# A change to a kernel

A Trainium2 kernel in Tile. Each change is traced through the code before it is run; then its result is given, and at the end why.

## The inputs

From the reference program:

~~~python
D_MODEL = 1024
BATCH = 1
SEQ = 512
DEPTH = 1
D_FF = 2816
RMS_EPS = 1e-6
N_DIR = 2
D_HYENA = 512
HYENA_ORDER = 2
HYENA_BANDS = 16
HYENA_EMB = 2 * HYENA_BANDS + 1
HYENA_FFN = 64
HYENA_MIN_DECAY = abs(math.log(1e-2)) / 1.5
HYENA_MAX_DECAY = abs(math.log(1e-2)) / 0.3
FILTER_EPS = 1e-6
D_RWKV = 512
RWKV_HEAD = 64
RWKV_HEADS = D_RWKV // RWKV_HEAD
DECAY_LORA = 64
AAA_LORA = 64
GATE_LORA = 160
GN_EPS = 64e-5
N_HY_IN = 3 * D_HYENA
N_RW_IN = 3 * D_RWKV + N_DIR * (DECAY_LORA + AAA_LORA) + GATE_LORA
N_GATE = 2 * D_MODEL
N_IN = N_HY_IN + N_RW_IN + N_GATE
DEPTH_2 = 2
N_A = DEPTH_2 // 2
N_B = DEPTH_2 - N_A
A_HEADS = 8
A_QK_DIM = D_MODEL // 2 // A_HEADS
A_V_DIM = D_MODEL // A_HEADS
A_QK_W = A_HEADS * A_QK_DIM
A_V_W = A_HEADS * A_V_DIM
A_IN_WIDTH = 2 * A_QK_W + A_V_W + 2 * A_HEADS + A_V_W
A_CHUNK = 128
B_HEADS = 8
B_Q_LORA = 384
B_KV_LORA = 256
B_NOPE = 128
B_ROPE = 64
B_V = 128
B_QBLOCK = 128
ROPE_THETA = 10000.0
D_FF_2 = 4 * D_MODEL
EPS = 1e-6
def setup_inputs(seed=0):
    out = dict(first_inputs(seed))
    for name, value in second_inputs(seed + 1).items():
        if name != "x":
            out[name + "_2"] = value
    return out
def setup_inputs(seed=0):
    import zlib
    import numpy as np
    out = dict(_drawn_inputs(seed))
    spreads = {}
    factors = {'rw_w2': 3.657,
     'rw_k_k': 5.124,
     'rw_k_a': 3.487,
     'rw_ln_w': 4.85,
     'rw_ln_b': 8.0,
     'ffn2_norm': 3.066,
     'norm_g_2': 3.071,
     'a_head_g_2': 8.0,
     'kv_ada_b_2': 3.66,
     'kv_norm_g_2': 8.0,
     'kv_latent_g_2': 8.0,
     'b_q_latent_g_2': 8.0}
    for name, (base, spread) in spreads.items():
        noise = np.random.default_rng([zlib.crc32(name.encode()), seed]).standard_normal(out[name].shape)
        drawn = base * np.exp(spread * noise) if base else spread * noise
        out[name] = __import__('jax').numpy.asarray(drawn.astype(out[name].dtype))
    for name, factor in factors.items():
        out[name] = (out[name] * factor).astype(out[name].dtype)
    return out
~~~

## The kernel

This version passes the check below. Parts that the changes do not touch are left out, as marked.

~~~python
import itertools
import math
from contextlib import ExitStack
import numpy as np
import concourse.bacc as bacc
import concourse.bass as bass
import concourse.tile as tile
from concourse import mybir
from concourse.bass_utils import run_bass_kernel_spmd
F32 = mybir.dt.float32
F32R = mybir.dt.float32r
I32 = mybir.dt.int32
AF = mybir.ActivationFunctionType
ALU = mybir.AluOpType
AX = mybir.AxisListType
PSUM = bass.MemoryType.PSUM
DRAM = bass.MemoryType.DRAM
EXP_HALF = math.exp(-0.5)
TWO_PI = 2.0 * math.pi
EVEN_ODD = np.concatenate([np.arange(0, 512, 2), np.arange(1, 512, 2)])
HALVES = (slice(0, 256), slice(256, 512))
_VECS = [
# ... lines 23 to 27 left out
_COL = {}
# ... lines 29 to 32 left out
N_COLS = _n
_CST = [
# ... lines 35 to 37 left out
_CS = {}
# ... lines 39 to 42 left out
N_CST = _n
N_EARLY = _CS["inv"]
def _columns(v):
    v = np.asarray(v).reshape(-1)
    pad = -len(v) % 128
    if pad:
        v = np.concatenate([v, np.zeros(pad, v.dtype)])
    return v.reshape(-1, 128).T
def _pad_cols(w, n):
    return np.concatenate([w, np.zeros(w.shape[:-1] + (n - w.shape[-1],), w.dtype)], axis=-1)
def _blocks(w):
    k, m = w.shape
    return np.ascontiguousarray(w.reshape(k // 128, 128, m // 128, 128).transpose(2, 1, 0, 3))
def _flat(w):
    b = _blocks(w)
    return np.ascontiguousarray(b.transpose(1, 0, 2, 3).reshape(128, -1, 128))
def _wide(w):
    k, m = w.shape
    return np.ascontiguousarray(w.reshape(k // 256, 2, 128, m // 512, 512).transpose(3, 0, 2, 1, 4))
def _constants():
    c = np.zeros((128, N_CST), np.float64)
    def put(name, v):
        v = np.asarray(v)
        c[: v.shape[0], _CS[name]: _CS[name] + v.shape[1]] = v
    i = np.arange(128)
    put("ident", np.eye(128))
    put("blk", (i[:, None] // 64 == i[None] // 64))
    same = i[:, None] // 64 == i[None] // 64
    put("tri", np.concatenate([
        same & (i[:, None] <= i[None]), same & (i[:, None] >= i[None])], 1))
    s, t = i[:, None] % 64, np.arange(64)[None]
    sign = np.where(i[:, None] < 64, -1.0, 1.0)
    put("mab", np.concatenate([sign * (s < t), sign * (s > t)], 1))
    put("mrb", np.concatenate([s <= t, s >= t], 1))
    put("i64", s == t)
    put("negt", -(EVEN_ODD / 511.0).reshape(4, 128).T)
    put("inv", np.tile((10000.0 ** (-np.arange(32) / 32.0))[:, None], (4, 1)))
    put("sgn", np.where(i // 32 % 2 == 0, -1.0, 1.0)[:, None])
    put("cmask", i[:, None] <= i[None])
    put("cneg", np.where(i[None] <= i[:, None], 0.0, -1e30))
    f, n = np.arange(256)[None], EVEN_ODD[:, None]
    half = TWO_PI * (f + 0.5) * (n + 0.5) / 1024.0
# ... lines 85 to 94 left out
def _arrays(p):
# ... lines 96 to 134 left out
    a["b_out"] = _blocks(f["b_w_out_2"][0])
    a["mlp1"] = np.stack([_blocks(w) for w in f["mlp_w1_2"]])
    a["mlp2"] = np.stack([_blocks(w) for w in f["mlp_w2_2"]])
    a["ada"] = np.concatenate([
# ... lines 139 to 151 left out
class _Pool:
    def __init__(s, K, name, side):
        s.K = K
        s.cm = K.tc.tile_pool(name=name, bufs=1, side=side, reuse_waits="tile")
        s.pool = s.cm.__enter__()
    def t(s, tag, bufs=1, dt=F32, shape=(128, 512)):
        s.K.n += 1
        return s.pool.tile(list(shape), dt, name=f"{tag}{s.K.n}", tag=tag, bufs=bufs)
    def pair(s, tag, bufs=1):
        t = s.t(tag, bufs, F32R, (128, 2, 512))
        return t[:, 0, :], t[:, 1, :]
    def load(s, tag, bufs, src, rows=128):
        t = s.t(tag, bufs)
        s.K.nc.sync.dma_start(t[0:rows, :], src)
        return t
    def close(s):
        s.cm.__exit__(None, None, None)
def _run(steps):
    for _ in steps:
        pass
def _step(side, n):
    for _ in range(n):
        next(side, None)
class _Kernel:
    NRAW, NW, NHOLD, NMM, NSM = 3, 3, 5, 4, 4
    def __init__(s, tc, nc, a, ctx):
        s.tc, s.nc, s.a, s.n = tc, nc, a, 0
        s.cp = ctx.enter_context(tc.tile_pool(name="const", bufs=1))
        s.pp = ctx.enter_context(tc.tile_pool(name="ps", bufs=1, space=PSUM))
        s.dp = ctx.enter_context(tc.tile_pool(name="dr", bufs=1, space=DRAM))
# ... lines 182 to 190 left out
    def mm(s):
        s.n += 1
        return s.pp.tile([128, 512], F32, name=f"mm{s.n}", tag="mm", bufs=s.NMM)
    def sm(s):
        s.n += 1
        return s.pp.tile([128, 512], F32, name=f"sm{s.n}", tag="sm", bufs=s.NSM)
    def const(s, shape, dt=F32):
        s.n += 1
        return s.cp.tile(list(shape), dt, name=f"c{s.n}")
    def dram(s, shape, dt=F32):
        s.n += 1
        return s.dp.tile(list(shape), dt, name=f"d{s.n}")
    def pool(s, name, side="left"):
        return _Pool(s, name, side)
    def col(s, name, k=0):
        o = _COL[name] + k
        return s.cols[:, o:o + 1]
    def cs(s, name, lo=0, hi=None):
        w, o, c = dict(_CST)[name], _CS[name], s.cst
        if o >= N_EARLY:
            o, c = o - N_EARLY, s.cst2
        return c[:, o + lo:o + (w if hi is None else hi)]
    def late(s, X):
        s.cst2 = X.t("cst2", shape=(128, N_CST - N_EARLY))
        s.nc.scalar.dma_start(s.cst2[:, :], s.a["cst"][:, N_EARLY:])
    def wload(s, ap, hold=False):
        nc = s.nc
        k = ap.shape[1]
        raw = s.wp.t("wr", s.NRAW, F32, (128, 8, 128))
        hi, lo = [(s.hp if hold else s.wp).t(n, s.NHOLD if hold else s.NW, F32R, (128, 8, 128)) for n in ("wh", "wl")]
        nc.sync.dma_start(raw[:, 0:k, :], ap)
        nc.scalar.copy(hi[:, 0:k, :], raw[:, 0:k, :])
        nc.vector.tensor_tensor(lo[:, 0:k, :], raw[:, 0:k, :], hi[:, 0:k, :].bitcast(F32), ALU.subtract)
        return hi, lo
    def split(s, src, pair, scale=None):
        nc = s.nc
        hi, lo = pair
        if scale is None:
            nc.scalar.copy(hi, src)
            nc.vector.tensor_tensor(lo, src, hi.bitcast(F32), ALU.subtract)
        else:
            nc.scalar.activation(hi, src, AF.Copy, scale=scale)
            nc.vector.scalar_tensor_tensor(lo, src, scale, hi.bitcast(F32), ALU.mult, ALU.subtract)
        return pair
    def mac(s, ps, w, x, start, stop):
        nc = s.nc
        (whi, wlo), (xhi, xlo) = w, x
        nc.tensor.matmul(ps, whi, xhi, start=start, stop=False)
        nc.tensor.matmul(ps, whi, xlo, start=False, stop=False)
        nc.tensor.matmul(ps, wlo, xhi, start=False, stop=stop)
    def linear(s, ps, ap, xs):
        n = ap.shape[1]
        parts = -(-n // 8)
        step = -(-n // parts)
        ws = [s.wload(ap[:, i:min(i + step, n)]) for i in range(0, n, step)]
        for k in range(n):
            hi, lo = ws[k // step]
            s.mac(ps, (hi[:, k % step, :], lo[:, k % step, :]), xs[k], k == 0, k == n - 1)
    def columns(s, blocks, xs, put):
        for m, ap in enumerate(blocks):
            ps = s.mm()
            s.linear(ps[:, :], ap, xs)
            put(m, slice(0, 512), ps[:, :])
    def weights(s):
        s.n += 1
        s.gp = s.pool(f"xg{s.n}", "right")
        s.xg, s.rg = [s.gp.pair("xg", 8) for _ in range(8)], s.gp.t("rg")
        s.wp = s.pool(f"w{s.n}", "right")
    def unweights(s):
        s.wp.close()
        s.gp.close()
    def hold(s, side="right"):
        s.n += 1
        s.hp = s.pool(f"hold{s.n}", side)
    def unhold(s):
        s.hp.close()
    def project(s, blocks, xs, put, then):
        ws = []
        for ts in HALVES:
            for m, ap in enumerate(blocks):
                if len(ws) == m:
                    ws.append(s.wload(ap, m < s.NHOLD))
                ps, (hi, lo) = s.mm(), ws[m]
                for k in range(len(xs)):
                    s.mac(ps[:, ts], (hi[:, k, :], lo[:, k, :]), [z[:, ts] for z in xs[k]], k == 0, k == len(xs) - 1)
                put(m, ts, ps[:, ts])
            then(ts)
    def lead(s, blocks, xs, hold=True, between=None):
        ws = [s.wload(ap, hold) for ap in blocks]
        ps = [s.mm() if hold and i < s.NMM else s.sm() for i in range(len(blocks))]
        for ts in HALVES:
            for k in range(len(xs)):
                for (hi, lo), p in zip(ws, ps):
                    s.mac(p[:, ts], (hi[:, k, :], lo[:, k, :]), [z[:, ts] for z in xs[k]], k == 0, k == len(xs) - 1)
            if between and ts == HALVES[0]:
                between()
        return ps
    def flat(s, ap):
        n, w = ap.shape[1], None
        for i in range(n):
            if i % 8 == 0:
                w = s.wload(ap[:, i:min(i + 8, n)])
            yield w[0][:, i % 8, :], w[1][:, i % 8, :]
    def wide(s, ap, xs):
        nc = s.nc
        kc = ap.shape[1]
        for n in range(ap.shape[0]):
            ps = [s.mm() for _ in range(4)]
            for i in range(kc):
                whi, wlo = [w.rearrange("p a b -> p (a b)").rearrange("p (k m) -> p k m", k=2) for w in s.wload(
                    ap[n, i].rearrange("p k (a b) -> p (k a) b", a=4))]
                for j in range(2):
                    k = 2 * i + j
                    for t in range(4):
                        ts = slice(128 * t, 128 * t + 128)
                        s.mac(ps[t][:, :], (xs[k][0][:, ts], xs[k][1][:, ts]), (whi[:, j, :], wlo[:, j, :]),
                              k == 0, k == 2 * kc - 1)
            for t in range(4):
                yield n, t, ps[t]
    def rstd(s, P, acc, n, eps=0, ones=None, tag="rs"):
        nc = s.nc
        ps = s.sm()
        nc.tensor.matmul(ps[:, :], s.ones[:, :] if ones is None else ones, acc[:, :], start=True, stop=True)
        r = P.t(tag)
        nc.scalar.activation(r[:, :], ps[:, :], AF.Sqrt, scale=1.0 / n, bias=s.eps[:, eps:eps + 1])
        nc.vector.reciprocal(r[:, :], r[:, :])
        return r
    def sumsq(s, P, acc, src, tag="sq"):
        nc = s.nc
        sq = P.t(tag, 2)
        nc.scalar.activation(sq[:, :], src, AF.Square)
        if acc is not None:
            nc.gpsimd.tensor_tensor(sq[:, :], acc[:, :], sq[:, :], ALU.add)
        return sq
    def squares(s, P, xs, ts, n, out):
        nc, acc = s.nc, [None, None]
        for k, x in enumerate(xs):
            q, eng = k % 2, (nc.vector, nc.gpsimd)[k % 2]
            sq = P.t("sa" if acc[q] is None else "sq", 4, shape=(128, 256))
# ... lines 330 to 335 left out
        ps = s.sm()
        acc = [t for t in acc if t is not None]
        for i, t in enumerate(acc):
            nc.tensor.matmul(ps[:, 0:256], s.ones[:, :], t[:, :], start=i == 0, stop=i == len(acc) - 1)
        nc.scalar.activation(out, ps[:, 0:256], AF.Sqrt, scale=1.0 / n, bias=s.eps[:, 0:1])
        nc.vector.reciprocal(out, out)
    def prep(s, P, x, gname):
        def half(ts):
            for k in range(8):
                s.split(x[k][:, ts], [z[:, ts] for z in s.xg[k]], s.col(gname, k))
            _run(s.squares(P, x, ts, 1024, s.rg[:, ts]))
        return half
    def normed(s, P, x, gname):
        nc, rs = s.nc, s.rg
        def half(ts):
            _run(s.squares(P, x, ts, 1024, rs[:, ts]))
            for k in range(8):
                t = P.t("g2", 3, shape=(128, 256))
                nc.vector.scalar_tensor_tensor(t[:, :], x[k][:, ts], s.col(gname, k), rs[:, ts], ALU.mult, ALU.mult)
                s.split(t[:, :], [z[:, ts] for z in s.xg[k]])
        return half
    def shifted(s, P, x, rs, mods, ts):
        nc = s.nc
        for k in range(8):
            t = P.t("g2", 3, shape=(128, 256))
            sc, sh = mods[0][:, k:k + 1], mods[1][:, k:k + 1]
            hi, lo = [z[:, ts] for z in s.xg[k]]
            nc.vector.scalar_tensor_tensor(t[:, :], x[k][:, ts], sc, rs[:, ts], ALU.mult, ALU.mult)
            nc.scalar.activation(hi, t[:, :], AF.Identity, bias=sh)
            nc.vector.scalar_tensor_tensor(lo, t[:, :], sh, hi.bitcast(F32), ALU.add, ALU.subtract)
    def modulated(s, P, x, mods):
        rs = P.t("rs", 2)
        def half(ts):
            _run(s.squares(P, x, ts, 1024, rs[:, ts]))
            s.shifted(P, x, rs, mods, ts)
        return rs, half
    def residual(s, P, x, y, gcol, ts):
        nc = s.nc
        rs = P.t("rs", 2)
        _run(s.squares(P, y, ts, 1024, rs[:, ts]))
        for k in range(8):
            t = P.t("g2", 3, shape=(128, 256))
            nc.vector.scalar_tensor_tensor(t[:, :], y[k][:, ts], gcol[:, k:k + 1], rs[:, ts], ALU.mult, ALU.mult)
            (nc.vector, nc.gpsimd)[k % 3 == 0].tensor_tensor(x[k][:, ts], x[k][:, ts], t[:, :], ALU.add)
    def mlp(s, X, x, l, gcol, follow, beside=None):
        nc, a = s.nc, s.a
        hs = s.xg
        first = s.lead([a["mlp1"][l, f] for f in range(5)], hs)
        s.unhold()
        P = s.pool(f"mlp{l}")
        y = [P.t("y", 8) for _ in range(8)]
        side = iter(beside() if beside else ())
        for q in range(4):
            h = []
            for f in range(8 * q, 8 * q + 8):
                if f < len(first):
                    ps = first[f]
                else:
                    ps = s.sm() if f == len(first) else s.mm()
                    s.linear(ps[:, :], a["mlp1"][l, f], hs)
                t = P.t("r", 3)
                nc.scalar.activation(t[:, :], ps[:, :], AF.Relu)
                nc.gpsimd.tensor_tensor(t[:, :], t[:, :], t[:, :], ALU.mult)
                h.append(s.split(t[:, :], P.pair("h", 8)))
                _step(side, 2 if f > 7 else 0)
            def put(m, ts, ps):
                if q == 0:
                    nc.scalar.copy(y[m][:, ts], ps)
                else:
                    nc.vector.tensor_tensor(y[m][:, ts], y[m][:, ts], ps, ALU.add)
                _step(side, 2)
            w = [a["mlp2"][l, m, :, 8 * q:8 * q + 8] for m in range(8)]
            if q < 3:
                s.columns(w, h, put)
            else:
                for _ in side:
                    pass
                s.hold()
                out, after = follow()
                def then(ts):
                    s.residual(X, x, y, gcol, ts)
                    after(ts)
                s.project(w, h, put, then)
        P.close()
        return out
    def ffn(s, X, x, wgu, wdn, follow, beside=None, rate=2, first=None, groups=(8, 7, 7)):
        nc, xg, rs = s.nc, s.xg, s.rg
        f0, first = 0, first or s.lead([wgu[f, j] for f in range(2) for j in range(2)], xg)
        s.unhold()
        P = s.pool("ffn")
        side = iter(beside() if beside else ())
        for n in groups:
            h = []
            for f in range(f0, f0 + n):
                if 2 * f < len(first):
                    pg, pu = first[2 * f:2 * f + 2]
                else:
                    pg, pu = [s.sm() if 2 * f == len(first) else s.mm() for _ in range(2)]
                    s.linear(pg[:, :], wgu[f, 0], xg)
                    s.linear(pu[:, :], wgu[f, 1], xg)
                t1, t2 = P.t("g", 2), P.t("up", 2)
                nc.vector.tensor_tensor(t1[:, :], pg[:, :], rs[:, :], ALU.mult)
                nc.scalar.activation(t1[:, :], t1[:, :], AF.Silu)
                nc.vector.tensor_tensor(t2[:, :], pu[:, :], rs[:, :], ALU.mult)
                nc.gpsimd.tensor_tensor(t1[:, :], t1[:, :], t2[:, :], ALU.mult)
                h.append(s.split(t1[:, :], P.pair("h", max(groups))))
                _step(side, rate if f > 5 else 0)
            def put(m, ts, ps):
                nc.vector.scalar_tensor_tensor(x[m][:, ts], ps, 0.5, x[m][:, ts], ALU.mult, ALU.add)
                _step(side, rate)
            w = [wdn[m, :, f0:f0 + n] for m in range(8)]
            f0 += n
            if f0 < 22:
                s.columns(w, h, put)
            else:
                for _ in side:
                    pass
                s.hold()
                out, after = follow()
                s.project(w, h, put, after)
        P.close()
        return out
def _reduce(K, ang, n):
    nc = K.nc
    big = 12582912.0
    nc.vector.tensor_scalar(n, ang, 1.0 / TWO_PI, big, ALU.mult, ALU.add)
    nc.vector.tensor_scalar(n, n, big, None, ALU.subtract)
    c1 = 6.28125
    c2 = float((np.array([TWO_PI - c1], np.float32).view(np.uint32) & np.uint32(0xFFFFF000)).view(np.float32)[0])
    c3 = float(np.float32(TWO_PI - c1 - c2))
    for c in (c1, c2, c3):
        nc.vector.scalar_tensor_tensor(ang, n, -c, ang, ALU.mult, ALU.add)
def _sin(K, ang):
    lim = 3.1415925
    K.nc.vector.tensor_scalar(ang, ang, lim, -lim, ALU.min, ALU.max)
    K.nc.scalar.activation(ang, ang, AF.Sin)
def _dft(K, P, j, shape, width=1536):
    raw = P.t("kt", shape=(128, width))[:, 0:1024]
    K.nc.sync.dma_start(raw, K.a["dft"][j])
    pair = [P.t(f"dft{j}", 2, F32R, (128, 1024)) for _ in range(2)]
    K.split(raw, [t[:, :] for t in pair])
    return [t.rearrange("p (k n) -> p k n", k=shape) for t in pair]
def _filters(K, kd):
    nc, a = K.nc, K.a
    P = K.pool("filters", "right")
# ... lines 481 to 485 left out
    ps = K.sm()
# ... lines 487 to 492 left out
    ps = K.sm()
# ... lines 494 to 500 left out
    for o in range(2):
        for hf in range(2):
# ... lines 503 to 510 left out
            for m in range(4):
# ... lines 512 to 524 left out
                for op in (ALU.add, ALU.subtract):
                    t = P.t("pqr", 2, shape=(128, 256))
                    nc.gpsimd.tensor_tensor(t[:, :], e[:, 0, :], e[:, 1, :], op)
                    pr = P.t("pq", 8, F32R, (128, 2, 256))
                    pq.append(K.split(t[:, :], (pr[:, 0, :], pr[:, 1, :])))
                yield
            yield
# ... lines 532 to 541 left out
            for f in range(2):
                eo = []
                for e in range(2):
                    ps = K.sm()
                    for ri, mat in enumerate((c0, s0)):
                        for m in range(2):
                            K.mac(ps[:, 256 * ri:256 * ri + 256], [z[:, 2 * e + m, 128 * f:128 * f + 128] for z in mat],
                                  pq[2 * (2 * e + m) + ri], m == 0, m == 1)
                    eo.append(ps)
                od, kt = P.t("od"), P.t("kt", shape=(128, 1536)).rearrange("p (j r c) -> p j r c", j=2, r=3)
                nc.scalar.copy(od[:, :], eo[1][:, :])
                for j, op in enumerate((ALU.add, ALU.subtract)):
                    nc.vector.tensor_tensor(kt[:, j, 0:2, :], eo[0].rearrange("p (r c) -> p r c", r=2),
                                            od.rearrange("p (r c) -> p r c", r=2), op)
# ... lines 556 to 561 left out
def _win_rest(K, P, ud, gd):
    nc, a = K.nc, K.a
    for m in range(12):
        ps = K.mm()
        K.linear(ps[:, :], a["w_in"][16 + m], K.xg)
        u = P.t("u", 2)
        nc.scalar.activation(u[:, :], ps[:, :], AF.Identity, scale=K.col("hcw", 12 + m), bias=K.col("hcb", m))
# ... lines 569 to 571 left out
    for m in range(16):
        ps = K.mm()
        K.linear(ps[:, :], a["w_in"][28 + m], K.xg)
        u = P.t("u", 2)
        nc.scalar.activation(u[:, :], ps[:, :], AF.Sigmoid)
        nc.sync.dma_start(gd[m], u[:, :])
def _hyena(K, P, D, mats, ud, kd, yd):
# ... lines 579 to 581 left out
    def zpair():
        Q, bufs = next(ring)
        t = Q.t("zt", bufs, F32R, (128, 2, 256))
        return t[:, 0, :], t[:, 1, :]
    def tok(src):
        for tt in range(4):
            ps = K.mm()
            o = 256 * (tt % 2) + tt // 2
            for p in range(2):
                nc.tensor.transpose(ps[:, 128 * p:128 * p + 128], src[p][:, o:o + 255:2], K.cs("ident"))
            yield tt, ps[:, 0:256]
    def spectrum(o, hf, zt):
        out = []
        for f in range(2):
# ... lines 596 to 599 left out
            for e in range(2):
                ps = K.mm()
                for ri, mat in enumerate((cm, sn)):
                    for k in range(2):
                        K.mac(ps[:, 256 * ri:256 * ri + 256], [z[:, 2 * e + k, 128 * f:128 * f + 128] for z in mat],
                              zt[2 * e + k], k == 0, k == 1)
                eo.append(ps)
            od = P.t("od")
            nc.scalar.copy(od[:, :], eo[1][:, :])
            ys = []
            for j, op in enumerate((ALU.add, ALU.subtract)):
                v, ms = P.t("v", 2), [P.t("m", 2) for _ in range(2)]
                nc.vector.tensor_tensor(v[:, :], eo[0][:, :], od[:, :], op)
                for r, m in enumerate(ms):
                    nc.vector.tensor_tensor(
                        m[:, :], v[:, :], kt[:, j, 256 * r:256 * r + 512], ALU.mult)
                for r, m in enumerate(ms):
                    nc.vector.tensor_tensor(v[:, 256 * r:256 * r + 256], m[:, 0:256], m[:, 256:512],
                                            ALU.add if r else ALU.subtract)
                ys.append(v)
            ab = []
            for op in (ALU.add, ALU.subtract):
                t = P.t("m", 2)
                nc.vector.tensor_tensor(t[:, :], ys[0][:, :], ys[1][:, :], op)
                ab.append(K.split(t[:, :], P.pair("ab", 8)))
            out.append(ab)
        return out
    def values(hf):
        u = D.t("kt", shape=(128, 1024)).rearrange("p (h t) -> p h t", h=2)
        for p in range(2):
            nc.sync.dma_start(u[:, p, :], ud[8 + 2 * hf + p])
        return [u[:, p, :] for p in range(2)]
    def channels(hf):
# ... lines 633 to 638 left out
        for tt, pt in tok([P.load("ut", 2, ud[2 * hf + p]) for p in range(2)]):
            x1t = P.t("x1t", 4, shape=(128, 256))
            nc.scalar.copy(x1t[:, :], pt)
            ps = K.mm()[:, 0:256]
            for f in range(2):
                for ri, mat in enumerate((ci, si)):
                    K.mac(ps, [z[:, f, 128 * tt:128 * tt + 128] for z in mat],
                          [z[:, 256 * ri:256 * ri + 256] for z in ab[f][tt // 2]], f + ri == 0, f + ri == 2)
            nc.vector.tensor_tensor(x1t[:, :], ps, x1t[:, :], ALU.mult)
            zt.append(K.split(x1t[:, :], zpair()))
        yield
        ab = spectrum(1, hf, zt)
        yield
        for p in range(2):
            x2 = P.load("ut", 2, ud[4 + 2 * hf + p])
            ps = K.mm()
            for e in range(2):
                for f in range(2):
                    for ri, mat in enumerate((ci, si)):
                        o = 256 * ri + 128 * p
                        K.mac(ps[:, 256 * e:256 * e + 256], [z[:, o:o + 128] for z in ab[f][e]],
                              [z[:, f, 256 * e:256 * e + 256] for z in mat], f + ri == 0, f + ri == 2)
            z = P.t("v", 2)
# ... lines 662 to 665 left out
    for _ in range(4):
        for z in steps:
            next(z, None)
def _c8(x):
    return x.rearrange("p (c t) -> p c t", c=8)
def _rwkv_in(K, P1, F, first, order, rd, sd):
    nc, a = K.nc, K.a
    c0 = F.t("c0", shape=(128, 16))
# ... lines 674 to 676 left out
    tdad = {}
    for i, m in enumerate(order):
        if i < len(first):
            ps = first[i]
        else:
            ps = K.mm()
            K.linear(ps[:, :], a["w_in"][m], K.xg)
        u = F.t(f"tdad{m}") if m in (12, 13) else P1.t("u", 2)
        nc.scalar.activation(u[:, :], ps[:, :], AF.Copy, scale=c0[:, m:m + 1])
# ... lines 686 to 709 left out
    def __init__(s, d):
        s.d = d
        s.order = list(range(8)) if d == 0 else list(range(7, -1, -1))
        s.b1, b2 = (0, 1) if d == 0 else (1, 0)
        s.r1, s.r2 = slice(32 * s.b1, 32 * s.b1 + 32), slice(32 * b2, 32 * b2 + 32)
def _rwkv_front(K, P, F, D, td, ad, rd, kd):
# ... lines 716 to 724 left out
    for p in range(4):
        r, k, kk = [F.load(n, 1, rd[j + p])[:, :] for n, j in (("lr", 0), ("lk", 4), ("lkk", 16))]
        ps = K.sm()
# ... lines 728 to 751 left out
        A, B = P.t("ar", 4, shape=(128, 8, 2, 64)), P.t("bk", 4, shape=(128, 8, 2, 64))
# ... lines 753 to 759 left out
        if d:
# ... lines 761 to 763 left out
            nc.sync.dma_start(kd[p], kr[:, :])
        D.ar.append(A)
        D.bk.append(B)
        ga, gr = P.t("ga", 4, shape=(128, 16, 64)), P.t("gr", 4, shape=(128, 16, 64))
# ... lines 768 to 801 left out
def _rwkv_back(K, P, D, rd, y0):
    nc, a, d, r1, r2 = K.nc, K.a, D.d, D.r1, D.r2
    vts, bts = [], []
    for p in range(4):
# ... lines 806 to 817 left out
        ps = K.sm()
# ... lines 819 to 821 left out
        ps = K.sm()
# ... lines 823 to 828 left out
            def u8(x):
                return x.rearrange("p (u t) -> p u t", u=8)
# ... lines 831 to 862 left out
        for c in range(8):
            for hh in range(2):
                hs = slice(64 * hh, 64 * hh + 64)
                u = 2 * c + hh
                nc.tensor.matmul(pz[hs, 64 * c:64 * c + 64], ga[0:64, u, :], gr[0:64, u, :], start=True, stop=True)
                nc.tensor.matmul(pm[hs, 64 * c:64 * c + 64], ga[0:64, u, :], bt[0:64, u, :], start=True, stop=True)
        nc.vector.tensor_tensor(A[:, :, 1, :], _c8(pz[:, :]), A[:, :, 1, :], ALU.add)
        nc.vector.tensor_tensor(A[:, :, 0, :], _c8(pm[:, :]), K.cs("i64").unsqueeze(1).to_broadcast([128, 8, 64]), ALU.add)
        vts.append(vt)
        bts.append(bt)
    st = [[None] for _ in range(4)]
    for n, c in enumerate(D.order[:-1]):
        for p in range(4):
            ps = K.sm()
            for hh in range(2):
                hs = slice(64 * hh, 64 * hh + 64)
                u = 2 * c + hh
                nc.tensor.matmul(ps[hs, 0:64], bts[p][:, u, :], vts[p][:, u, :], start=True, stop=n == 0)
                if n:
                    nc.tensor.matmul(ps[hs, 0:64], D.ar[p][hs, c, 0, :], st[p][n][hs, :], start=False, stop=True)
            z = P.t(f"st{p}", 7, shape=(128, 64))
            nc.vector.tensor_scalar(z[:, :], ps[:, 0:64], D.pc[:, 8 * p + c:8 * p + c + 1], None, ALU.mult)
            st[p].append(z)
    for p in range(4):
        ps = K.sm()
        for n, c in enumerate(D.order):
            for hh in range(2):
                hs = slice(64 * hh, 64 * hh + 64)
                u = 2 * c + hh
                nc.tensor.matmul(ps[hs, 64 * c:64 * c + 64], vts[p][:, u, :], D.gr[p][:, u, :], start=True, stop=n == 0)
                if n:
                    nc.tensor.matmul(ps[hs, 64 * c:64 * c + 64], st[p][n][hs, :], D.ar[p][hs, c, 1, :],
                                     start=False, stop=True)
        y = P.t("t1")
        if d == 0:
# ... lines 898 to 903 left out
def _rwkv_tail(K, T, p, y, rd, sd, kd):
# ... lines 905 to 912 left out
    ps = K.sm()
# ... lines 914 to 917 left out
    ps = K.sm()
    nc.tensor.matmul(ps[:, :], br[:, :], kr[:, :], start=True, stop=True)
    nc.vector.tensor_tensor(v[:, :], ps[:, :], v[:, :], ALU.mult)
    ps, r = K.sm(), T.t("rv", 2, shape=(128, 8))
# ... lines 922 to 925 left out
    gate = K.sm()
    nc.tensor.matmul(gate[:, :], g0[:, 128 * p:128 * p + 128], s0[:, :], start=True, stop=False)
    nc.tensor.matmul(gate[:, :], g1[0:32, 128 * p:128 * p + 128], s1[0:32, :], start=False, stop=True)
    ps = K.sm()
    for j in range(4):
# ... lines 931 to 936 left out
    nc.vector.tensor_tensor(z[:, :], z[:, :], gate[:, :], ALU.mult)
    K.split(z[:, :], K.xg[4 + p])
def _mixer(K, xd, kd):
    nc, a = K.nc, K.a
    gd, ud, yh, y0, rd, sd, kr = [K.dram([n, 128, 512]) for n in (16, 12, 4, 4, 20, 2, 4)]
    order = (12, 13, 4, 0, 8, 5, 1, 9, 6, 2, 10, 7, 3, 11, 14, 15)
    first = K.lead([a["w_in"][m] for m in order[:5]], K.xg)
    K.unhold()
    P1, R, F = K.pool("win", "right"), K.pool("rwkv"), K.pool("front")
    low = _rwkv_in(K, P1, F, first, order, rd, sd)
    fwd, bwd = _Dir(0), _Dir(1)
    _rwkv_front(K, R, F, fwd, *low, rd, kr)
    for _ in _rwkv_back(K, R, fwd, rd, y0):
# ... lines 950 to 952 left out
    D = K.pool("dft")
# ... lines 954 to 957 left out
    C = K.pool("conv", "right")
# ... lines 959 to 961 left out
    T = K.pool("tail")
    K.weights()
    M1 = K.pool("merge1", "right")
    for p in range(4):
        K.split(M1.load("g", 8, yh[p])[:, :], K.xg[p])
    def gated(P, j, m, name, bufs):
        g = P.load("g", bufs, gd[8 * j + m])
        ps = K.mm()
        K.linear(ps[:, :], a[name][m], K.xg[4 * j:4 * j + 4])
        nc.vector.tensor_tensor(g[:, :], g[:, :], ps[:, :], ALU.mult)
        return g
# ... lines 973 to 977 left out
    X = K.pool("x")
    K.hold("left")
    M = K.pool("merge2")
    x = [X.load("x", 8, xd[k]) for k in range(8)]
    merged = []
    for m in range(8):
        g = gated(M, 1, m, "rw_out", 3)
        nc.vector.tensor_tensor(g[:, :], g[:, :], hy[m][:, :], ALU.add)
        merged.append(K.split(g[:, :], K.xg[m] if m < 4 else M.pair("merged", 4)))
    M1.close()
    def put(m, ts, ps):
        nc.vector.tensor_tensor(x[m][:, ts], x[m][:, ts], ps, ALU.add)
    half = K.prep(X, x, "g2")
    K.project([a["w_out"][m] for m in range(8)], merged, put, half)
    M.close()
    return x, X
def _rotary(K, Y, P):
    nc = K.nc
    K.sin, K.cos = Y.t("sin"), Y.t("cos")
# ... lines 997 to 1007 left out
def _ada(K, X, mods, layer, Y=None):
    nc, a = K.nc, K.a
    P = K.pool(f"ada{layer}", "right")
# ... lines 1011 to 1015 left out
    for g4 in range(groups):
        accs = []
        for j in range(4):
            acc = P.t("acc", 4)
            for k in range(8):
# ... lines 1021 to 1028 left out
                if k % 2:
                    yield
            accs.append(acc)
        ps = K.sm()
        for j in range(4):
# ... lines 1034 to 1046 left out
    def part(i):
        return raw[:, 8 * i:8 * i + 8]
    def times(x, g, plus):
        t = X.t("modc", 9, shape=(128, 8))
        nc.vector.scalar_tensor_tensor(t[:, :], x, plus, K.cols[:, g:g + 8], ALU.add, ALU.mult)
        return t
    n = _COL["ng"] + 32 * layer
    mods.append((times(part(1), n, 1.0), part(0), times(part(2), n + 8, 0.0),
                 times(part(4), n + 16, 1.0), part(3), times(part(5), n + 24, 0.0)))
    if layer == 1:
        mods.append((times(part(7), _COL["kvg"], 1.0), part(6)))
def _mlstm(K, X, x, gcol, follow):
    nc, a = K.nc, K.a
    hs = K.xg
    first = K.lead([a["aw_g"][0]] + [a["aw_qk"][m] for m in range(4)], hs)
    K.unhold()
    P = K.pool("mlstm")
    ps = first[0]
    ig, lf, e, mn = P.t("mx", 2), P.t("wt", 2), P.t("mx", 2), P.t("wt", 2)
    fs = slice(32, 40)
# ... lines 1067 to 1070 left out
    nc.scalar.activation(e[fs, :], e[fs, :], AF.Ln, bias=1.0)
    nc.vector.tensor_scalar(mn[fs, :], lf[fs, :], 0.0, None, ALU.min)
    nc.vector.tensor_tensor(mn[fs, :], mn[fs, :], e[fs, :], ALU.subtract)
    lft = P.t("lft", shape=(128, 4, 8))
# ... lines 1075 to 1107 left out
    for m in range(8):
        if m < 4:
            ps = first[1 + m]
        else:
            ps = K.mm()
            K.linear(ps[:, :], a["aw_qk"][m], hs)
        t = P.t("qk", 8)
        nc.scalar.activation(t[:, :], ps[:, :], AF.Copy, scale=1.0 if m < 4 else 0.125)
        qk.append(t)
    vt = [P.t("v", 4, shape=(128, 8, 129)) for _ in range(4)]
    for t in range(4):
        nc.gpsimd.memset(vt[t][:, :, 128:129], 1.0)
    for n, t, ps in K.wide(a["aw_v"], hs):
        nc.scalar.copy(vt[t][:, 4 * n:4 * n + 4, 0:128], ps.rearrange("p (h e) -> p h e", h=4))
    og = []
    for m in range(8):
        ps = K.mm()
        K.linear(ps[:, :], a["aw_o"][m], hs)
        t = P.t("og", 8)
        nc.scalar.activation(t[:, :], ps[:, :], AF.Sigmoid)
        og.append(t)
    hn = [P.t("hn", 4, shape=(128, 8, 128)) for _ in range(4)]
    def finish(h0, n, small):
        den, ssq, sc = [small[:, i, 0:n, :] for i in range(3)]
        nc.vector.tensor_tensor(den, den, ent[:, h0:h0 + n, :], ALU.max)
        nc.vector.reciprocal(den, den)
        nc.vector.tensor_tensor(sc, den, den, ALU.mult)
        nc.vector.tensor_tensor(sc, sc, ssq, ALU.mult)
        nc.scalar.activation(sc, sc, AF.Sqrt, scale=1.0 / 128, bias=K.eps[:, 0:1])
        nc.vector.reciprocal(sc, sc)
        nc.vector.tensor_tensor(sc, sc, den, ALU.mult)
        for i in range(n):
            h, ps = h0 + i, K.sm()
            for t in range(4):
                nc.vector.tensor_scalar(hn[t][:, h, :], hn[t][:, h, :], sc[:, i, t:t + 1], None, ALU.mult)
                nc.tensor.transpose(ps[:, 128 * t:128 * t + 128], hn[t][:, h, :], K.cs("ident"))
            t2 = P.t("t2", 2)
            nc.vector.scalar_tensor_tensor(t2[:, :], ps[:, :], K.col("hg", h), og[h][:, :], ALU.mult, ALU.mult)
            K.split(t2[:, :], K.xg[h])
    def scores(h):
        hp = slice(64 * (h % 2), 64 * (h % 2) + 64)
        q, k = qk[h // 2], qk[4 + h // 2]
        pb = K.sm()
        nc.tensor.matmul(pb[:, :], sel[:, h, :], mp[:, :], start=True, stop=True)
        ss = []
        for j in range(4):
            o = 128 * j
            ps = K.mm()
            nc.tensor.matmul(ps[:, o:512], k[hp, o:o + 128], q[hp, o:512], start=True, stop=True)
            wt, st = P.t("wt", 2), P.t(f"ss{j}", 2, shape=(128, 512 - o))
            nc.scalar.activation(wt[:, o:512], pb[:, o:512], AF.Exp, scale=-1.0, bias=gt[:, j, h:h + 1])
            nc.vector.scalar_tensor_tensor(st[:, :], wt[:, o:512], 1.0, ps[:, o:512], ALU.min, ALU.mult)
            nc.gpsimd.tensor_tensor(st[:, 0:128], st[:, 0:128], K.cs("cmask"), ALU.mult)
            ss.append(st)
        return ss
    groups, ss, small = {0: 3, 3: 3, 6: 2}, scores(0), None
    for h in range(8):
        nxt = scores(h + 1) if h < 7 else None
        done = None
        if h in groups:
            done = (h0, groups[h0], small) if h else None
            h0, small = h, P.t("small", 2, shape=(128, 3, 4, 4))
        for t in range(4):
            ps = K.sm()
            for j in range(t + 1):
                nc.tensor.matmul(ps[:, 0:129], ss[j][:, 128 * (t - j):128 * (t - j) + 128], vt[j][:, h, :],
                                 start=j == 0, stop=j == t)
            nc.scalar.copy(hn[t][:, h, :], ps[:, 0:128])
            nc.scalar.activation(small[:, 0, h - h0, t:t + 1], ps[:, 128:129], AF.Abs)
            sq = P.t("sqh", 2, shape=(128, 128))
            nc.scalar.activation(sq[:, :], hn[t][:, h, :], AF.Square, accum_out=small[:, 1, h - h0, t:t + 1])
        ss = nxt
        if done:
            finish(*done)
    finish(h0, groups[h0], small)
    P.close()
    return _out(K, X, x, a["aw_out"], gcol, follow)
def _out(K, X, x, w, gcol, follow):
    P = K.pool("out")
    y = [P.t("y", 8) for _ in range(8)]
    K.hold()
    def put(m, ts, ps):
        K.nc.scalar.copy(y[m][:, ts], ps)
    out, after = follow()
    def then(ts):
        K.residual(X, x, y, gcol, ts)
        after(ts)
    K.project([w[m] for m in range(8)], K.xg, put, then)
    P.close()
    return out
def _mla(K, X, x, rs, mods, gcol, follow):
    nc, a = K.nc, K.a
    kva = K.lead([a["kv_a"][m] for m in (2, 3, 0, 1)], K.xg)
    for ts in HALVES:
        K.shifted(X, x, rs, mods, ts)
    K.unhold()
    P = K.pool("mla")
    def rotate(pa, pb, out):
        t = P.t("pe", 3)
        nc.vector.tensor_tensor(out, pa, K.cos[:, :], ALU.mult)
        nc.vector.tensor_tensor(t[:, :], pb, K.sin[:, :], ALU.mult)
        nc.gpsimd.tensor_tensor(out, out, t[:, :], ALU.add)
    def latent(products, gname, out):
        n, cs, rs = len(products), [], P.t("rl")
        for ps in products:
            t = P.t("lat", 3)
            nc.scalar.copy(t[:, :], ps[:, :])
            cs.append(t)
        stats = [K.squares(X, cs, ts, 128 * n, rs[:, ts]) for ts in HALVES]
        for z in stats:
            next(z)
        yield
        for z in stats:
            _run(z)
        for m in range(n):
            nc.vector.scalar_tensor_tensor(cs[m][:, :], cs[m][:, :], K.col(gname, m), rs[:, :], ALU.mult, ALU.mult)
            t = P.t("pt", 2, F32R, (128, 1280)) if n == 2 else P.t("latp", 3, F32R, (128, 1024))
            out.append(K.split(cs[m][:, :], (t[:, 0:512], t[:, 512:1024])))
    kr = P.t("kr")
    rotate(kva[0][:, :], kva[1][:, :], kr[:, :])
    ckv, cq = [], []
    steps = latent(kva[2:], "klg", ckv)
    next(steps)
    qa = K.lead([a["q_a"][m] for m in range(3)], K.xg, False, lambda: _run(steps))
    steps = latent(qa, "qlg", cq)
    next(steps)
    kn, w = [], K.flat(a["kv_n"])
    for h in range(8):
        ps = K.mm()
        for k in range(2):
            K.mac(ps[:, :], next(w), ckv[k], k == 0, k == 1)
        t = P.t("kn", 8)
        nc.scalar.copy(t[:, :], ps[:, :])
        kn.append(t)
        if h == 7:
            _run(steps)
    vt = [P.t("v", 4, shape=(128, 1024)) for _ in range(4)]
    for n, t, ps in K.wide(a["kv_v"], ckv):
        nc.scalar.copy(vt[t][:, 512 * n:512 * n + 512], ps[:, :])
    qn, w = [], K.flat(a["q_b"])
    for h in range(8):
        ps = K.mm()
        for k in range(3):
            K.mac(ps[:, :], next(w), cq[k], k == 0, k == 2)
        t = P.t("qn", 8)
        nc.scalar.copy(t[:, :], ps[:, :])
        qn.append(t)
    qa, qr = [], []
    for m in range(8):
        ps = K.mm()
        for k in range(3):
            K.mac(ps[:, :], next(w), cq[k], k == 0, k == 2)
        if m < 4:
            t = P.t("qr", 4)
            nc.scalar.copy(t[:, :], ps[:, :])
            qr.append(t)
        else:
            t = qr[m - 4]
            rotate(t[:, :], ps[:, :], t[:, :])
    scale = 192.0 ** -0.5
    def probabilities(h):
# ... lines 1269 to 1271 left out
        for t in range(4):
            n, ts = 128 * t + 128, slice(128 * t, 128 * t + 128)
            ps = K.mm()
            nc.tensor.matmul(ps[:, 0:n], qn[h][:, ts], kn[h][:, 0:n], start=True, stop=False)
            nc.tensor.matmul(ps[:, 0:n], qr[h // 2][hp, ts], kr[hp, 0:n], start=False, stop=True)
            nc.vector.tensor_tensor(ps[:, ts], ps[:, ts], K.cs("cneg"), ALU.add)
            mx, sm = P.t("mxs", 4, shape=(128, 1)), P.t("sum", 4, shape=(128, 1))
# ... lines 1279 to 1283 left out
            nc.vector.tensor_scalar(pe[:, :], pe[:, :], sm[:, :], None, ALU.mult)
            out.append(pe)
        return out
    nxt = probabilities(0)
    for h in range(8):
# ... lines 1289 to 1297 left out
        ps = K.sm()
# ... lines 1299 to 1301 left out
        nc.scalar.copy(t2[:, :], ps[:, :])
        K.split(t2[:, :], K.xg[h])
    P.close()
    return _out(K, X, x, a["b_out"], gcol, follow)
def _program(tc, nc, a, out):
    with ExitStack() as ctx:
        K = _Kernel(tc, nc, a, ctx)
        mods = []
        K.weights()
        F = K.pool("x1")
        x = [F.t("x", 8) for _ in range(8)]
        K.hold()
        gu = a["ffn1_gu"]
        for ts in HALVES:
            for k in range(8):
                nc.sync.dma_start(x[k][:, ts], a["x"][k, :, ts])
            for k in range(8):
                K.split(x[k][:, ts], [z[:, ts] for z in K.xg[k]], K.col("g1", k))
            if ts == HALVES[0]:
                ws = [K.wload(gu[f, j], True) for f in range(2) for j in range(2)]
        stats = [K.squares(F, x, ts, 1024, K.rg[:, ts]) for ts in HALVES]
        for z in stats:
            next(z)
        first = [K.mm() for _ in ws]
        for ts, z in zip(HALVES, stats):
            for (hi, lo), p in zip(ws, first):
                for k in range(8):
                    K.mac(p[:, ts], (hi[:, k, :], lo[:, k, :]), [z[:, ts] for z in K.xg[k]], k == 0, k == 7)
            _run(z)
        def mixer():
            xd, half = K.dram([8, 128, 512]), K.normed(F, x, "gm")
            def after(ts):
                half(ts)
                for k in range(8):
                    nc.sync.dma_start(xd[k, :, ts], x[k][:, ts])
            return xd, after
        kd = K.dram([2, 2, 2, 128, 1536])
        xd = K.ffn(F, x, a["ffn1_gu"], a["ffn1_dn"], mixer, lambda: _filters(K, kd), 1, first)
        F.close()
        x, X = _mixer(K, xd, kd)
        K.late(X)
        def layer0():
            rs, half = K.modulated(X, x, mods[0])
            rf = X.t("rs", 2)
            def after(ts):
                _run(K.squares(X, x, ts, 1024, rf[:, ts]))
                for k in range(8):
                    nc.vector.scalar_tensor_tensor(x[k][:, ts], x[k][:, ts], K.col("gf", k), rf[:, ts], ALU.mult, ALU.mult)
                half(ts)
            return rs, after
        def layer1():
            return K.modulated(X, x, mods[2])
        def end():
            def after(ts):
                for k in range(8):
                    nc.sync.dma_start(out[k, :, ts], x[k][:, ts])
            return None, after
        K.ffn(X, x, a["ffn2_gu"], a["ffn2_dn"], layer0, lambda: _ada(K, X, mods, 0))
        _mlstm(K, X, x, mods[0][2], lambda: K.modulated(X, x, mods[0][3:5]))
        Y = K.pool("rotary")
# ... lines 1362 to 1364 left out
        K.mlp(X, x, 1, mods[1][5], end)
        K.unhold()
        X.close()
        K.unweights()
def kernel(**inputs):
    a = _arrays(inputs)
    nc = bacc.Bacc("TRN2", target_bir_lowering=False, num_devices=1)
    aps = {k: nc.dram_tensor(k, v.shape, mybir.dt.from_np(v.dtype), kind="ExternalInput").ap() for k, v in a.items()}
    out = nc.dram_tensor("out", (8, 128, 512), F32, kind="ExternalOutput").ap()
    with tile.TileContext(nc) as tc:
        _program(tc, nc, aps, out)
    r = run_bass_kernel_spmd(nc, [a], core_ids=[0])
    y = np.asarray(r.results[0]["out"]).reshape(1024, 512)
    return np.ascontiguousarray(y.T)[None]
~~~

## The check

Each version is built for the chip and then run in the instruction-level simulator with its race detector on. The run must end, and the outputs must be finite and agree with the reference within bounds. A version can fail by a data race, a semaphore race, a deadlock, NaN or inf, wrong values, a read of memory that it has not written, or a refusal by the build. The simulator fills memory that was never written with NaN and refuses most reads of bytes that still belong to an earlier tile. Tile gives a tile its slot at its first write; tiles of one tag take their slots in the order in which the code first writes them, while other ready work may be reordered; a deadlock over slots is found when the kernel is built.

## Change 1, to the kernel above

~~~diff
--- before.py
+++ after.py
@@ -238,11 +238,11 @@
         nc.tensor.matmul(ps, whi, xhi, start=start, stop=False)
         nc.tensor.matmul(ps, whi, xlo, start=False, stop=False)
         nc.tensor.matmul(ps, wlo, xhi, start=False, stop=stop)
-    def linear(s, ps, ap, xs):
+    def linear(s, ps, ap, xs, hold=False):
         n = ap.shape[1]
         parts = -(-n // 8)
         step = -(-n // parts)
-        ws = [s.wload(ap[:, i:min(i + step, n)]) for i in range(0, n, step)]
+        ws = [s.wload(ap[:, i:min(i + step, n)], hold) for i in range(0, n, step)]
         for k in range(n):
             hi, lo = ws[k // step]
             s.mac(ps, (hi[:, k % step, :], lo[:, k % step, :]), xs[k], k == 0, k == n - 1)
@@ -264,19 +264,24 @@
         s.hp = s.pool(f"hold{s.n}", side)
     def unhold(s):
         s.hp.close()
-    def project(s, blocks, xs, put, then):
+    def project(s, blocks, xs, put, then, early=0):
         ws = []
         for ts in HALVES:
-            for m, ap in enumerate(blocks):
-                if len(ws) == m:
-                    ws.append(s.wload(ap, m < s.NHOLD))
-                ps, (hi, lo) = s.mm(), ws[m]
+            m = 0
+            while m < len(blocks):
+                n = (early or 2) if len(ws) < (early or 2) else 1
+                while len(ws) < m + n:
+                    ws.append(s.wload(blocks[len(ws)], len(ws) >= early if early else len(ws) < s.NHOLD))
+                ps = [s.mm() for _ in range(n)]
                 for k in range(len(xs)):
-                    s.mac(ps[:, ts], (hi[:, k, :], lo[:, k, :]), [z[:, ts] for z in xs[k]], k == 0, k == len(xs) - 1)
-                put(m, ts, ps[:, ts])
+                    for p, (hi, lo) in zip(ps, ws[m:m + n]):
+                        s.mac(p[:, ts], (hi[:, k, :], lo[:, k, :]), [z[:, ts] for z in xs[k]], k == 0, k == len(xs) - 1)
+                for p in ps:
+                    put(m, ts, p[:, ts])
+                    m += 1
             then(ts)
-    def lead(s, blocks, xs, hold=True, between=None):
-        ws = [s.wload(ap, hold) for ap in blocks]
+    def lead(s, blocks, xs, hold=True, between=None, early=0):
+        ws = [s.wload(ap, hold and i >= early) for i, ap in enumerate(blocks)]
         ps = [s.mm() if hold and i < s.NMM else s.sm() for i in range(len(blocks))]
         for ts in HALVES:
             for k in range(len(xs)):
@@ -380,8 +385,7 @@
     def mlp(s, X, x, l, gcol, follow, beside=None):
         nc, a = s.nc, s.a
         hs = s.xg
-        first = s.lead([a["mlp1"][l, f] for f in range(5)], hs)
-        s.unhold()
+        first = s.lead([a["mlp1"][l, f] for f in range(5)], hs, early=s.NW)
         P = s.pool(f"mlp{l}")
         y = [P.t("y", 8) for _ in range(8)]
         side = iter(beside() if beside else ())
@@ -392,7 +396,9 @@
                     ps = first[f]
                 else:
                     ps = s.sm() if f == len(first) else s.mm()
-                    s.linear(ps[:, :], a["mlp1"][l, f], hs)
+                    s.linear(ps[:, :], a["mlp1"][l, f], hs, f < 8)
+                    if f == 7:
+                        s.unhold()
                 t = P.t("r", 3)
                 nc.scalar.activation(t[:, :], ps[:, :], AF.Relu)
                 nc.gpsimd.tensor_tensor(t[:, :], t[:, :], t[:, :], ALU.mult)
@@ -1166,7 +1172,7 @@
         done = None
         if h in groups:
             done = (h0, groups[h0], small) if h else None
-            h0, small = h, P.t("small", 2, shape=(128, 3, 4, 4))
+            h0, small = h, P.t("small", 2, shape=(128, 3, 3, 4))
         for t in range(4):
             ps = K.sm()
             for j in range(t + 1):
@@ -1192,7 +1198,7 @@
     def then(ts):
         K.residual(X, x, y, gcol, ts)
         after(ts)
-    K.project([w[m] for m in range(8)], K.xg, put, then)
+    K.project([w[m] for m in range(8)], K.xg, put, then, K.NW)
     P.close()
     return out
 def _mla(K, X, x, rs, mods, gcol, follow):
~~~

### Trace

1. Hunks in order.
 - `linear` gains `hold=False` and hands it to `wload`: tags `wh`/`wl` in `hp` (5 slots) or `wp` (3 slots).
 - `project` gains `early`, a `while` loop over groups of n blocks, several `mm` PSUM tiles at once, and a new hold choice.
 - `lead` gains `early`: the first `early` weights come from `wp`.
 - `mlp` calls `lead` with `early=s.NW` and no longer closes `hp` there.
 - `mlp` loads f = 5..7 with `hold` true and closes `hp` at f = 7.
 - `small` in `_mlstm` shrinks from (128,3,4,4) to (128,3,3,4).
 - `_out` passes `K.NW` to `project`.

2. `project` with early = 0 (ffn, mlp, `_mixer`). First trip: `len(ws)` is 0, so n = 2. Two loads run with `len(ws) < s.NHOLD`, 0 and 1, both in `hp`. Two `mm` tiles are taken. Next m = 2, `len(ws)` = 2, n = 1, one load per trip. Blocks 2, 3, 4 go to `hp` and 5, 6, 7 to `wp`: 5 held, 3 not, which fills each pool exactly. In the second half `len(ws)` is 8, so n = 1 and nothing is loaded. The last trip has m = 7 and `ws[7:8]`. The held set is the same as under `m < s.NHOLD`.

3. Does the moving `m` spoil the indices? `ws[m:m + n]` is read inside the k loop, before `for p in ps: put(m, ts, p[:, ts]); m += 1`. With n = 3 the calls are put(0), put(1), put(2), and m ends at 3. `ps` is a list of tiles and `p[:, ts]` slices one. No block is skipped or repeated.

4. `project` with early = 3 (`_out`). First trip n = 3; the flag `len(ws) >= early` is False for 0, 1, 2, so `wp` holds all three. Then m = 3 with `len(ws)` 3 gives n = 1, and blocks 3..7 are loaded with flag True: five in `hp`. Blocks 0..2 must survive in `wp` until the second half. Is there another `wload` in between? `then(ts)` runs `residual` and `after`; the latter is `K.modulated`, the printed `layer1`, or `end`: squares, shifts and DMAs, no weight load. A fourth `wp` load comes only with the next `lead`, behind the second-half matmuls in the code, so its slot wait is on work that does not need it.

5. PSUM in the groups. `mm` has 4 slots, and at most 3 tiles are open at once. The first writes are p0, p1, p2 at k = 0, the order of the `mm()` calls. Interleaved accumulation would be harmful in one bank, since the Trainium skill's PSUM page says a `first_mm` matmul clears the written bits of its whole 2 KiB bank over the quadrants. Here each tile is [128,512] fp32, one whole bank, so three open groups sit in three banks. Within a tile, `start` falls on k = 0's first matmul and `stop` on k = 7's last, as before. A slot is freed by `put`, which reads the bank and depends on nothing later.

6. Input order: `_out` reads `K.xg[k]`, and `after(HALVES[0])` overwrites `K.xg[k][:, 0:256]`. All eight blocks have read that half when `then(ts)` is recorded, and the second half reads columns 256..511. Merging in `_mixer` reads xg[0..3] and then `prep` rewrites them by the same halves. The column ranges keep these apart, and Tile orders the same-range write after the reads.

7. `lead` in `mlp`: five blocks, `hold and i >= early`. i = 0, 1, 2 go to `wp`, i = 3, 4 to `hp`. The three `wp` slots are those of the project before it, and `hp` is still open from that `_out`'s `K.hold()`. Could `lead` and `project` wait on each other? `lead` waits for the second half of `project`; that half needs only its own weights, `xg` and `mm`. The waits point one way. The other `lead` calls have early = 0, and `i >= 0` keeps them held; `hold=False` in `_mla` stays False.

8. f = 5, 6, 7 in `mlp`: `s.linear(..., hs, f < 8)`. mlp1 blocks have 8 k-slices, so parts = 1, step = 8, one load each. `hp` now takes 2 + 3 = 5 tiles in the mlp, matching its five slots after the five of the project; f = 5 reuses the slot of project block 5. No more than five are live. At f = 8 the flag is False and `wp` is used, its earlier occupants being the last `mlp2` blocks that `columns` loads in q = 0, whose matmuls precede in the code.

9. Is `s.unhold()` reached exactly once, at the right time? `len(first)` is 5, so f = 7 takes the else branch, in q = 0 only. The close follows the matmuls of f = 7. Before it only `P = s.pool(f"mlp{l}")`, left side, is opened, while `hp` is on the right, so the right stack is gp, wp, hold. The side generator steps by `2 if f > 7 else 0` in the f loop and by 2 in `put`, so a generator such as `_ada`, which opens a right pool, does not start before the `columns` of q = 0, behind the close at f = 7. The caller of the first mlp is in left-out lines, so its `beside` cannot be read in full; `_ada` itself contains `yield` and is lazy. At q = 3 `s.hold()` opens a fresh pool, so the count balances, also for the final `K.unhold()`.

10. Space: `hp` now coexists with the mlp pool during q = 0. `hp` is 5 × 2 × 4 KiB = 40 KiB, and P is y 16, r 6, h 32 KiB. The same P and a 40 KiB `hp` already coexist at q = 3, where `s.hold()` precedes `P.close()`, with no side's pool open, as in q = 0 up to the close at f = 7. The peak does not rise at that spot.

11. `small`: groups are {0:3, 3:3, 6:2}. Writes use `h - h0`, largest 2 (h = 2, 5) and 1 for h = 7. `finish` slices `0:n` with n = 3, 3, 2 and reads `sc[:, i, t:t + 1]` with i < n. Axis 1 of length 3 serves den, ssq, sc. A third axis of 3 covers every index, and h0 changes only after `done` has captured the old tile. Two slots still serve the old and new group.

12. Operand legality: no new instruction kind appears, and the matmuls are the same F32R pairs over the same 256 columns. Both `hp` and `wp` tiles have shape (128,8,128); the ffn's last group has 7 slices in both weights and `xs`.

13. Weighing: no fault was reached. The riskiest new access is the second-half read in `_out` of blocks 0..2 held in the three-slot `wp`; `len(ws) >= early` puts the other five into `hp`, so nothing rotates onto those slots. The late `unhold` beside unseen `beside` code is the remaining uncertainty. The forecast is that the version passes.

Verdict before the run: it passes the check (chance of passing: 91 in 100).

### Result

The version passed the check.

## Why change 1 passed

A near version deadlocked:

~~~text
DeadlockException: Deadlock detected!
Tile wh3078_18217 (needed by I-18220, InstTensorCopy from kernel.py::222) is waiting for a slot of tag 'wh' of pool 'hold3047' (bufs=5); all of that tag's slots are held by wh3058_18057, wh3062_18089, wh3066_18121, wh3070_18153, wh3074_18185.
Tile wr3165_18691 (needed by I-18694, InstDMACopy from kernel.py::221) is waiting for a slot of tag 'wr' of pool 'w1373' (bufs=3); all of that tag's slots are held by wr3077_18216, wr3159_18679, wr3162_18685.
If the tiles on a line above must be live at the same time, raise bufs= for their tag or give some of them another tag.
  line 1380, in kernel: with tile.TileContext(nc) as tc:
~~~

From that version to this one:

~~~diff
--- before.py
+++ after.py
@@ -422,5 +422,5 @@
                     s.residual(X, x, y, gcol, ts)
                     after(ts)
-                s.project(w, h, put, then, 2)
+                s.project(w, h, put, then)
         P.close()
         return out
@@ -1173,5 +1173,5 @@
         if h in groups:
             done = (h0, groups[h0], small) if h else None
-            h0, small = h, P.t("small", 2, shape=(128, 3, 4, 4))
+            h0, small = h, P.t("small", 2, shape=(128, 3, 3, 4))
         for t in range(4):
             ps = K.sm()
~~~

The place that could most easily break is the fit of eight `project` weights into two small pools. All eight must stay live until the second half, because `ws` is reloaded only while `len(ws) < m + n`. With NHOLD 5 and NW 3 there is room for exactly eight. The rule `len(ws) >= early if early else len(ws) < s.NHOLD` keeps that split: `early=0` holds blocks 0 to 4 and puts 5 to 7 in `wp`; `early=s.NW` puts 0 to 2 in `wp` and holds 3 to 7.

The near version passed 2 in `mlp`'s last `s.project(w, h, put, then, 2)`. Blocks 2 to 7, six of them, then went to `hp`. The message shows this: `wh3078_18217` waits for a slot of `wh` in `hold3047` (bufs=5), with five `wh` tiles holding all slots. Those five are released only by second-half matmuls, and the sixth is needed in the first half. The raw tile `wr3077_18216`, most likely that load's own, stays held, so `wr` fills too. Which `mlp` call is meant the message does not say.

The deciding rule, from the code and the message, is that tiles live together may not outnumber their tag's slots. The build found this, so no program reached a chip.

The trace in hindsight. Steps 2 and 4 decided it: five held and three in `wp` for both values of `early` in use. Step 4 has one false clause: "the printed `layer1`, or `end`" as what `_out` gets. The printed `_mlstm` call passes `lambda: K.modulated(X, x, mods[0][3:5])`; `end` goes to `K.mlp`, and the `_mla` call is left out. The conclusion for the printed call survives, since `modulated` loads no weight.

Step 9 rested on the unseen `beside` of the first `mlp`, and steps 4 and 6 partly on left-out lines. The pass settles the doubts on the later `unhold`, the space of step 10 and the smaller `small` tile in the simulator.

To carry over. When a change redirects tiles between two pools, count for each caller and argument value how many must be live at once against each tag's slots; here 8 blocks need at most 5 held and 3 in `wp`.
